# A change to a kernel

A Trainium2 kernel in raw Bass. Each change is traced through the code before it is run; then its result is given, and at the end why.

## The inputs

From the reference program:

~~~python
D_MODEL = 1024
BATCH = 1
SEQ = 512
DEPTH = 1
N_META = 16
BLOCK = 128
PAD = BLOCK - N_META
CHUNK = 64
HG_HEADS = D_MODEL // 128
HG_DK = 128
HG_DV = 128
HG_KDIM = HG_HEADS * HG_DK
HG_WIDTH = HG_HEADS * HG_DV
DA_HEADS = D_MODEL // 128
DA_D = 64
DA_WIDTH = DA_HEADS * 2 * DA_D
ROPE_DIM = DA_D // 4
ROPE_THETA = 500000.0
EPS = 1e-6
PROJ_SIZES = (HG_KDIM, HG_KDIM, HG_WIDTH, HG_WIDTH,
              DA_WIDTH, DA_WIDTH, DA_WIDTH, DA_WIDTH, D_MODEL, D_MODEL)
PROJ_WIDTH = sum(PROJ_SIZES)
kernel_name = "hgrn2_diffattn_gated_hybrid"
_drawn_inputs = setup_inputs
def setup_inputs(seed: int = 0) -> dict:
    key = jax.random.key(seed)
    ks = jax.random.split(key, 14)
    f32 = jnp.float32
    nrm = lambda k, shape, s: jax.random.normal(k, shape, f32) * s
    return {
        "x": nrm(ks[0], (BATCH, SEQ, D_MODEL), 1.0),
        "meta_tokens": nrm(ks[1], (N_META, D_MODEL), 1.0),
        "norm_g": 1.0 + nrm(ks[2], (DEPTH, D_MODEL), 0.02),
        "w_in": nrm(ks[3], (DEPTH, D_MODEL, PROJ_WIDTH), D_MODEL ** -0.5),
        "hg_lb_logits": nrm(ks[4], (DEPTH + 1, HG_KDIM), 0.5),
        "hg_norm_g": 1.0 + nrm(ks[5], (DEPTH, HG_DV), 0.02),
        "da_lambda": nrm(ks[6], (DEPTH, 4, DA_D), 0.1),
        "da_norm_g": 1.0 + nrm(ks[7], (DEPTH, 2 * DA_D), 0.02),
        "w_branch_a": nrm(ks[8], (DEPTH, HG_WIDTH, D_MODEL), HG_WIDTH ** -0.5),
        "w_branch_b": nrm(ks[9], (DEPTH, DA_WIDTH, D_MODEL), DA_WIDTH ** -0.5),
        "w_out": nrm(ks[10], (DEPTH, D_MODEL, D_MODEL), D_MODEL ** -0.5),
        "final_g": 1.0 + nrm(ks[11], (D_MODEL,), 0.02),
    }
def setup_inputs(seed=0):
    import zlib
    import numpy as np
    out = dict(_drawn_inputs(seed))
    spreads = {}
    factors = {'norm_g': 3.44, 'hg_norm_g': 8.0, 'da_norm_g': 8.0, 'final_g': 2.827}
    for name, (base, spread) in spreads.items():
        noise = np.random.default_rng([zlib.crc32(name.encode()), seed]).standard_normal(out[name].shape)
        drawn = base * np.exp(spread * noise) if base else spread * noise
        out[name] = __import__('jax').numpy.asarray(drawn.astype(out[name].dtype))
    for name, factor in factors.items():
        out[name] = (out[name] * factor).astype(out[name].dtype)
    return out
~~~

## The kernel

This version passes the check below. Parts that the changes do not touch are left out, as marked.

~~~python
import numpy as np
import concourse.bass as bass
from concourse import mybir
F32 = mybir.dt.float32
F32R = mybir.dt.float32r
BF16 = mybir.dt.bfloat16
U32 = mybir.dt.uint32
ALU = mybir.AluOpType
ACT = mybir.ActivationFunctionType
AX = mybir.AxisListType
P = 128
D = 1024
SEQ = 512
META = 16
TOK = META + SEQ
KT = D // P
HEADS = D // P
CH = SEQ // P
NT = CH + 1
EPS = 1e-6
LAM_INIT = 0.2
DA_D = 64
SCALE = DA_D ** -0.5
ROPE_DIM = DA_D // 4
ROPE_THETA = 500000.0
NEG = -1e30
LEVELS = [1 << i for i in range(7)]
MASKED = 6
X_ORDER = (0, 1, CH, 2, 3)
HQ, HF, HI, HZ, AQ, AK, AV, AZ, GA, GB = (i * D for i in range(10))
UNIT = 1024
SLOTS = 4
RAW = 2
SECTIONS = 8
COLS = (HF, HQ, AK, AQ, HI, HZ, AV, AZ)
AHEAD = 4
T0 = SECTIONS * HEADS
T_UNITS = 4 * KT
O0 = T0 + T_UNITS
ALL_UNITS = O0 + 8
HG_STEPS = ["diag", "l1", "l2", "l4", "l8", "l16", "l32", "l64", "keys", "values", "sums", "out", "turn"]
AT_STEPS = ["s0", "s1", "values", "t0", "s2", "a0", "t1", "a1", "t2", "s3", "a2", "t3", "a3", "turn"]
HG, AT = len(HG_STEPS), len(AT_STEPS)
HG_AT = dict(zip(HG_STEPS, (3, 6, 9, 12, 15, 18, 21, 24, 27, 29, 32, 35, 40)))
AT_AT = dict(zip(AT_STEPS, (20, 25, 28, 30, 31, 33, 36, 38, 42, 44, 46, 51, 54, 60)))
# ... lines 46 to 65 left out
def build(nc, x, meta_tokens, norm_g, w_in, lb_logits, hg_norm_g, da_lambda, da_norm_g,
# ... lines 67 to 73 left out
    def at(name, shape, dt, offset):
        size = int(np.prod(shape[1:])) * (2 if dt == BF16 else 4)
        return nc.alloc_sbuf_tensor_at(name, shape, dt, offset=offset), offset + (size + 31) // 32 * 32
    base = 16512
    uT_hi, o = at("uT_hi", [P, KT, TOK], F32R, base)
    uT_lo, o = at("uT_lo", [P, KT, TOK], F32R, o)
    w_raw, o = at("w_raw", [P, RAW, UNIT], F32, o)
    w_hi, o = at("w_hi", [P, SLOTS, UNIT], F32R, o)
    w_lo, o = at("w_lo", [P, SLOTS, UNIT], F32R, o)
    region_o = o
    x_in, o2 = at("x_in", [P, NT, D], F32, region_o)
# ... lines 85 to 102 left out
    aa, o = at("aa", [P, CH, P], F32, o)
    tg, _ = at("tg", [P, 4, SEQ], F32, region_w)
    region_m = o
    kk, o = at("kk", [P, TOK], F32, o)
# ... lines 107 to 144 left out
    def cols(n):
        taken[0] += n
        return small[:, taken[0] - n:taken[0]]
# ... lines 148 to 152 left out
    ps = nc.alloc_psum_tensor("ps", [P, 8, 512], F32)
    def bank(i):
        return ps[:, i, :]
    B_HG, B_S, B_T, B_A = 3, 4, 6, 7
    PAIR = ps[:, 0:2, 0:TOK // 2]
# ... lines 158 to 161 left out
    xres_loaded, stored = sem("xres_loaded"), sem("stored")
    w_loaded = [sem(f"w_loaded{i}") for i in range(RAW)]
    slot_free = sem("slot_free")
    hi_ready, lo_ready, w_used = sem("hi_ready"), sem("lo_ready"), sem("w_used")
# ... lines 166 to 183 left out
    o_done, o_taken, o_sq, o_own, o_ms, o_rstd, y_ready = (sem(n) for n in (
        "o_done", "o_taken", "o_sq", "o_own", "o_ms", "o_rstd", "y_ready"))
    def convert_hi(act, u, slot, loads):
        act.wait_ge(w_loaded[slot % RAW], 16 * loads)
        if not isinstance(u, int) or u >= SLOTS:
            act.wait_ge(w_used, u - SLOTS + 1)
        act.activation(w_hi[:, slot, :], w_raw[:, slot % RAW, :], ACT.Copy).then_inc(hi_ready, 1)
    def convert_lo(eng, u, slot):
        eng.wait_ge(hi_ready, u + 1)
        eng.tensor_tensor(w_lo[:, slot, :], w_raw[:, slot % RAW, :], w_hi[:, slot, :].bitcast(F32),
                          ALU.subtract).then_inc(lo_ready, 1)
    def hg(h, step):
        return HG * (h + 1) + HG_STEPS.index(step) + 1
    def atn(h, step):
        return AT * (h + 1) + AT_STEPS.index(step) + 1
    def n_keys(b):
        return META + (b + 1) * P
    block = nc.Block()
    with block:
        @block.sync
        def _(sp):
            def load(u, slot, src):
                if not isinstance(u, int):
                    sp.wait_ge(lo_ready, u - RAW + 1)
                    sp.sem_inc(slot_free, 1)
                elif u >= RAW:
                    sp.wait_ge(lo_ready, u - RAW + 1)
                slot = slot % RAW
                sp.dma_start(w_raw[:, slot, :].rearrange("p (k n) -> p k n", k=src.shape[1]), src) \
                    .then_inc(w_loaded[slot], 16)
            def section(h, s, u, slot):
                load(u, slot, w_in[:, :, bass.ds(h * P + COLS[s], P)])
# ... lines 216 to 232 left out
            with sp.Fori(0, HEADS - 1) as h:
                for p in range(SECTIONS):
                    section(h if p < 4 else h + 1, (p + 4) % 8, SECTIONS * h + AHEAD + p, p % 4)
            for p in range(SECTIONS - AHEAD):
                section(HEADS - 1, AHEAD + p, T0 - 4 + p, p)
            for d in range(2):
                for j, col in enumerate((GA, GB)):
                    load(T0 + 2 * d + j, 2 * d + j, w_in[:, :, col + d * P:col + (d + 1) * P])
            for d in range(2):
                for j, w in enumerate((w_branch_a, w_branch_b)):
                    load(T0 + 4 + 2 * d + j, 2 * d + j, w[:, :, d * P:(d + 1) * P])
            with sp.Fori(0, KT // 2 - 1) as i:
                for dd in range(2):
                    u = T0 + 8 + 8 * i + 4 * dd
                    at_d = i * (2 * P) + (2 + dd) * P
                    load(u, 0, w_in[:, :, bass.ds(at_d + GA, P)])
                    load(u + 1, 1, w_in[:, :, bass.ds(at_d + GB, P)])
                    load(u + 2, 2, w_branch_a[:, :, bass.ds(at_d, P)])
                    load(u + 3, 3, w_branch_b[:, :, bass.ds(at_d, P)])
            for c in range(4):
                load(O0 + c, c, w_out[:, 2 * c:2 * c + 2, 0:512])
            sp.wait_ge(w_used, O0 - 2)
            for i in range(CH):
                sp.dma_start(x_res[:, i, :], x[i * P:(i + 1) * P, :]).then_inc(xres_loaded, 16)
            sp.dma_start(g_fin[:, :], final_g.rearrange("(a n) -> a n", a=1).to_broadcast([P, D])) \
                .then_inc(xres_loaded, 16)
            for c in range(4):
                load(O0 + 4 + c, c, w_out[:, 2 * c:2 * c + 2, 512:1024])
            for i in range(CH):
                sp.wait_ge(y_ready, i + 1)
# ... lines 263 to 280 left out
        def _(pe):
            def three(dst, w, rhs, start, stop):
                pe.matmul(dst, w[0], rhs[0], start=start, stop=False, skip_group_check=True)
                pe.matmul(dst, w[0], rhs[1], start=False, stop=False, skip_group_check=True)
                return pe.matmul(dst, w[1], rhs[0], start=False, stop=stop, skip_group_check=True)
# ... lines 286 to 316 left out
            def merge_gate(i, ks):
                n = T0 + i
                if ks[0] == 0:
                    pe.wait_ge(lo_ready, n + 1)
                    pe.wait_ge(sec_taken, n - 1)
                for k in ks:
                    w = tuple(a[:, i, k * P:(k + 1) * P] for a in (w_hi, w_lo))
                    rhs = tuple(a[:, k, META:TOK] for a in (uT_hi, uT_lo))
                    last = three(bank(0 if i % 2 == 0 else 2), w, rhs, k == 0, k == KT - 1)
                if ks[-1] == KT - 1:
                    last.then_inc(w_used, 1)
            def half_section(s, half):
                n = (TOK if s == 0 else SEQ) // 2
                dst = PAIR[:, half, :] if s == 0 else bank(2)[:, half * n:(half + 1) * n]
                at_t = half * n + TOK - 2 * n
                pe.wait_ge(lo_ready, s + 1)
                pe.wait_ge(u_ready_lo, (3, NT)[half])
                for k in range(KT):
                    last = three(dst, tuple(a[:, s, k * P:(k + 1) * P] for a in (w_hi, w_lo)),
                                 tuple(a[:, k, at_t:at_t + n] for a in (uT_hi, uT_lo)), k == 0, k == KT - 1)
                if half == 1:
                    last.then_inc(w_used, 1)
# ... lines 339 to 353 left out
            def level(h, e):
# ... lines 355 to 362 left out
                if e == 7:
                    pe.wait_ge(sec_taken, SECTIONS * h + 5)
                    pe.transpose(dst[0:META, 256:256 + P], vT_a[:, 0:META], ident[:, :])
                for c in range(CH):
# ... lines 367 to 380 left out
            def keys_token_major(h):
                pe.wait_ge(lvl_ready, 7 * h + 7)
                pe.wait_ge(lvl_taken, 8 * h + 8)
                for c in range(CH - 1):
                    pe.transpose(bank(B_HG)[:, c * P:(c + 1) * P],
                                 kk[:, META + c * P:META + (c + 1) * P], ident[:, :])
                pe.transpose(bank(B_HG)[0:META, (CH - 1) * P:], kk[:, 0:META], ident[:, :]).then_inc(hg_done, 1)
            def values_token_major(vT, b, done):
                for c in range(CH):
                    mm = pe.transpose(bank(b)[:, c * P:(c + 1) * P],
                                      vT[:, META + c * P:META + (c + 1) * P], ident[:, :])
                mm.then_inc(done, 1)
            def state_sums(h):
                pe.wait_ge(va_ready, h + 1)
                g = bank(B_HG)
                for c in range(CH - 1):
                    pe.matmul(g[:, (c + 1) * P:(c + 2) * P], k_tok[:, c, :], v_a[:, c, :], start=True, stop=True)
                pe.matmul(g[:, 0:P], k_tok[0:META, CH - 1, :], v_a[0:META, CH, :], start=True, stop=True) \
                    .then_inc(hg_done, 1)
            def outputs(h):
                pe.wait_ge(st_ready, h + 1)
                for c in range(CH):
                    dst = bank(B_HG)[:, c * P:(c + 1) * P]
                    pe.matmul(dst, aa[:, c, :], v_a[:, c, :], start=True, stop=False)
                    mm = pe.matmul(dst, qq[:, c * P:(c + 1) * P], st[:, c, :], start=False, stop=True)
                mm.then_inc(hg_done, 1)
            def turn(h, branch, b, done):
                pe.wait_ge(on_ready, 2 * h + 1 + branch)
                for c in range(CH):
                    mm = pe.transpose(bank(b)[:, c * P:(c + 1) * P], on[:, c, :], ident[:, :])
                mm.then_inc(done, 1)
# ... lines 412 to 422 left out
                def meta(comp):
                    return three(bank(B_T)[:, comp * META:(comp + 1) * META],
                                 tuple(a[half[comp], q_b] for a in (qT_hi, qT_lo)),
                                 tuple(a[half[comp], 0:META] for a in (kT_hi, kT_lo)), True, True)
# ... lines 427 to 452 left out
            def attend(h, b):
                pe.wait_ge(pT_ready, 4 * h + b + 1)
                dst = bank(B_A)[:, b * P:(b + 1) * P]
                for j in range(b + 1):
                    three(dst, (pT_hi[:, j, :], pT_lo[:, j, :]), (vb_hi[:, j, :], vb_lo[:, j, :]), j == 0, False)
                three(dst, (pT_hi[0:META, CH, :], pT_lo[0:META, CH, :]),
                      (vb_hi[0:META, CH, :], vb_lo[0:META, CH, :]), False, True).then_inc(at_done, 1)
            def head(h, last):
                for t in range(SECTIONS * KT):
                    p, g = t // KT, t % KT
                    if p < SECTIONS - AHEAD or not last:
                        groups(SECTIONS * h + AHEAD + p, (p + AHEAD) % SECTIONS, p % SLOTS, [g])
                    else:
                        merge_gate(p - 4, [g])
# ... lines 467 to 474 left out
                    if t == AT_AT["values"]:
                        pe.wait_ge(sec_taken, SECTIONS * h + 7)
                        pe.wait_ge(og_ready, 2 * h + 2)
                        values_token_major(vT_b, B_T, at_done)
# ... lines 479 to 499 left out
            def product(u, slot, rhs, dst):
                pe.wait_ge(lo_ready, u + 1)
                for k in range(KT):
                    w = tuple(a[:, slot, k * P:(k + 1) * P] for a in (w_hi, w_lo))
                    last = three(dst, w, tuple(a[:, k, :] for a in rhs), k == 0, k == KT - 1)
                last.then_inc(w_used, 1)
            u_x = tuple(a[:, :, META:TOK] for a in (uT_hi, uT_lo))
            branches = (oa_hi, oa_lo), (ob_hi, ob_lo)
            pe.wait_ge(sec_taken, T0 + 4)
            pe.wait_ge(oglo_ready, 2 * HEADS)
            for d in range(2):
                for j in range(2):
                    product(T0 + 4 + 2 * d + j, 2 * d + j, branches[j], bank(4 * d + 2 + j))
            with pe.Fori(0, KT // 2 - 1) as i:
                for dd in range(2):
                    u = T0 + 8 + 8 * i + 4 * dd
                    for j in range(2):
                        pe.wait_ge(gate_taken, 4 * i + 2 * dd + j + 1)
                        product(u + j, j, u_x, bank(4 * dd + j))
                    for j in range(2):
                        pe.wait_ge(y_taken, 4 * i + 2 * dd + j + 1)
                        product(u + 2 + j, 2 + j, branches[j], bank(4 * dd + 2 + j))
            pe.wait_ge(y_taken, 2 * KT - 2)
            for j in range(2):
                for c in range(4):
                    pe.wait_ge(lo_ready, O0 + 4 * j + c + 1)
                    if j == 1 and c == 0:
                        pe.wait_ge(y_taken, 2 * KT)
# ... lines 528 to 538 left out
        def _(act):
# ... lines 540 to 543 left out
            act.activation(warm, half_neg, ACT.Square)
            act.sem_inc(og_ready, 2)
            act.sem_inc(hg_done, HG)
            act.sem_inc(at_done, AT)
            act.sem_inc(gate_ready, 2)
            act.sem_inc(oghi_ready, 2)
            act.sem_inc(gate_taken, 4)
            def square_x(n):
                i = X_ORDER[n]
                m = P if i < CH else META
                act.wait_ge(*((x_loaded[i], 16) if i < CH else (meta_in, 16)))
                if n > 0:
                    act.wait_ge(x_squared, n)
                act.activation(x_sq[0:m, :], x_in[0:m, i, :], ACT.Square, accum_out=ss[0:m, i:i + 1]) \
                    .then_inc(x_squared, 1)
            def turned_x(n):
                i = X_ORDER[n]
                act.wait_ge(x_turned, n + 1)
                if i == CH:
                    act.activation(uT_hi[:, :, 0:META], bank(3)[:, 0:KT * META].rearrange("p (k t) -> p k t", k=KT),
                                   ACT.Copy).then_inc(u_ready_hi, 1)
                    return
                for g in range(2):
                    ins = act.activation(uT_hi[:, 4 * g:4 * g + 4, META + i * P:META + (i + 1) * P],
                                         bank(4 + 2 * (i % 2) + g).rearrange("p (k t) -> p k t", k=4), ACT.Copy)
                ins.then_inc(u_ready_hi, 1)
            square_x(0)
            square_x(1)
            square_x(2)
            turned_x(0)
            square_x(3)
            convert_hi(act, 0, 0, 1)
            turned_x(1)
            square_x(4)
            turned_x(2)
            turned_x(3)
            convert_hi(act, 1, 1, 1)
            turned_x(4)
            convert_hi(act, 2, 2, 2)
            act.wait_ge(v_pre, 4)
            act.activation(lam2, lam2, ACT.Exp).then_inc(a_pre, 1)
            act.wait_ge(v_pre, 7)
            act.activation(e_0, e_0, ACT.Exp).then_inc(a_pre, 1)
            act.activation(e_1, e_1, ACT.Exp).then_inc(a_pre, 1)
            def take(h, s):
                act.wait_ge(w_used, SECTIONS * h + s + 1)
                first = isinstance(h, int) and h == 0
                pair = lambda t: t.rearrange("p (b t) -> p b t", b=2)
                if s == 0:
                    act.wait_ge(hg_done, hg(h - 1, "keys"))
                    act.activation(pair(kk[:, :]), PAIR, ACT.Tanh, scale=0.5).then_inc(sec_taken, 1)
                elif s == 1:
                    act.wait_ge(hg_done, hg(h - 1, "diag"))
                    act.activation(q_raw[:, :], bank(2), ACT.Copy).then_inc(sec_taken, 1)
                elif s == 2:
                    act.wait_ge(at_done, atn(h - 1, "a3"))
                    act.activation(pair(kT[:, :]), PAIR, ACT.Copy).then_inc(sec_taken, 1)
                elif s == 3:
                    act.wait_ge(at_done, atn(h - 1, "a3"))
                    act.activation(qT[:, :], bank(2), ACT.Copy).then_inc(sec_taken, 1)
                elif s == 4:
                    act.wait_ge(hg_done, hg(h - 1, "values"))
                    act.activation(pair(vT_a[:, :]), PAIR, ACT.Copy).then_inc(sec_taken, 1)
                elif s == 6:
                    act.wait_ge(at_done, atn(h - 1, "t0"))
                    act.activation(pair(vT_b[:, :]), PAIR, ACT.Copy).then_inc(sec_taken, 1)
                else:
                    act.wait_ge(gate_ready, 2 * h + (2 if s == 5 else 3))
                    act.activation(th_z[:, :], bank(2), ACT.Tanh, scale=0.5)
                    act.activation(z_g[:, :], bank(2), ACT.Copy, scale=(gain_a if s == 5 else gain_b)) \
                        .then_inc(sec_taken, 1)
            for n in range(AHEAD):
                convert_hi(act, n + 3, (n + 3) % SLOTS, (n + 3) // RAW + 1)
                if n > 0:
                    take(0, n - 1)
            def square(h, branch, b, done, step):
                act.wait_ge(done, step)
                act.activation(sq[:, :, :].rearrange("p c d -> p (c d)"), bank(b), ACT.Square) \
                    .then_inc(o_squared, 1)
            def exps(h, b):
                act.wait_ge(nb_ready, 4 * h + b + 1)
                act.wait_ge(at_done, atn(h - 1, f"t{b + 2}") if b < 2 else atn(h, f"t{b - 2}"))
                n = n_keys(b)
                for comp in range(2):
                    e = (e1, e2)[comp][:, b % 2, :]
                    if b < CH - 1:
                        ins = act.activation(e[:, 0:n], bank(B_S + comp)[:, 0:n], ACT.Exp, bias=nb[:, comp:comp + 1],
                                             scale=SCALE, accum_out=lsum[:, comp:comp + 1])
                    else:
                        act.activation(e[:, 0:META], bank(B_T)[:, comp * META:(comp + 1) * META], ACT.Exp,
                                       bias=nb[:, comp:comp + 1], scale=SCALE, accum_out=lsum2[:, comp:comp + 1])
                        ins = act.activation(e[:, META:n], bank(B_S + comp), ACT.Exp, bias=nb[:, comp:comp + 1],
                                             scale=SCALE, accum_out=lsum[:, comp:comp + 1])
                    ins.then_inc(exp_done, 1)
            def probs_out(h, b):
                act.wait_ge(at_done, atn(h, f"t{b}"))
                if b == 0:
                    act.activation(vb_hi[0:META, CH, :], bank(B_T)[0:META, 256:256 + P], ACT.Copy)
                act.activation(pT_hi[:, 0:b + 1, :].rearrange("p j q -> p (j q)"), bank(B_T)[:, 0:(b + 1) * P],
                               ACT.Copy)
                act.activation(pT_hi[0:META, CH, :], bank(B_T if b < CH - 1 else B_A)[0:META, 3 * P:], ACT.Copy) \
                    .then_inc(pThi_ready, 1)
            def values_out(h, b, v, done, step, ready):
                act.wait_ge(done, step)
                act.activation(v[:, 0:CH, :].rearrange("p c d -> p (c d)"), bank(b), ACT.Copy).then_inc(ready, 1)
            def rotated_hi(h, n):
                act.wait_ge(rotated, 2 * h + n + 1)
                act.activation((kT_hi, qT_hi)[n][:, :], (kT, qT)[n][:, :], ACT.Copy).then_inc(rothi_ready, 1)
            def split_hi(h, branch):
                act.wait_ge(og_ready, 2 * h + 3 + branch)
                act.activation((oa_hi, ob_hi)[branch][:, bass.ds(h, 1), :].rearrange("p a t -> p (a t)"),
                               og[:, :], ACT.Copy).then_inc(oghi_ready, 1)
            def head(h, last):
                def period(p):
                    if p == 0:
                        take(h, 3)
                    elif p <= SECTIONS - AHEAD:
                        take(h, p + 3)
                    elif not last:
                        take(h + 1, p - 5)
                    else:
                        gate_out(p - 5)
                    u = SECTIONS * h + 7 + p
                    convert_hi(act, u, (7 + p) % SLOTS, SECTIONS // RAW * h + (7 + p) // RAW + 1)
                period(0)
                rotated_hi(h, 0)
                period(1)
                period(2)
                rotated_hi(h, 1)
                exps(h, 0)
                period(3)
                act.wait_ge(hg_done, hg(h, "keys"))
                act.activation(k_tok[:, 0:CH - 1, :].rearrange("p c d -> p (c d)"), bank(B_HG)[:, 0:(CH - 1) * P],
                               ACT.Copy)
                act.activation(k_tok[0:META, CH - 1, :], bank(B_HG)[0:META, (CH - 1) * P:], ACT.Copy) \
                    .then_inc(ktok_ready, 1)
                exps(h, 1)
                values_out(h, B_T, vb_hi, at_done, atn(h, "values"), vbhi_ready)
                values_out(h, B_HG, v_a, hg_done, hg(h, "values"), va_ready)
                probs_out(h, 0)
                period(4)
                exps(h, 2)
                square(h, 0, B_HG, hg_done, hg(h, "out"))
                probs_out(h, 1)
                period(5)
                probs_out(h, 2)
                split_hi(h, 0)
                exps(h, 3)
                period(6)
                probs_out(h, 3)
                square(h, 1, B_A, at_done, atn(h, "a3"))
                period(7)
                split_hi(h, 1)
            def gate_out(i):
                act.wait_ge(w_used, T0 + i + 1)
                if i == 0:
                    act.wait_ge(on_ready, 2 * HEADS - 1)
                act.activation(tg[:, i, :], bank(0 if i % 2 == 0 else 2), ACT.Tanh, scale=0.5) \
                    .then_inc(sec_taken, 1)
            with act.Fori(0, HEADS - 1) as h:
                head(h, False)
            head(HEADS - 1, True)
            gate_out(3)
            def merge_hi(d):
                act.wait_ge(m_sum, d + 1)
                act.activation(m_hi[:, bass.ds(d, 1), :].rearrange("p a t -> p (a t)"), t_m[:, 0, :], ACT.Copy,
                               scale=0.5).then_inc(mhi_ready, 1)
            def ahead(u, at_u, loads):
                convert_hi(act, u, at_u % SLOTS, loads)
            for u in range(T0 + 7, T0 + 9):
                ahead(u, u, u // RAW + 1)
            merge_hi(0)
            for u in range(T0 + 9, T0 + 11):
                ahead(u, u, u // RAW + 1)
            merge_hi(1)
            with act.Fori(0, KT // 2 - 1) as i:
                for dd in range(2):
                    for j in range(4):
                        at_u = T0 + 11 + 4 * dd + j
                        ahead(8 * i + at_u, at_u, 8 // RAW * i + at_u // RAW + 1)
                        if j in (1, 2):
                            g = j - 1
                            act.wait_ge(w_used, T0 + 8 * i + 8 + 4 * dd + g + 1)
                            act.wait_ge(y_taken, 4 * i + 2 * dd + 2 + g + 1)
                            act.activation(t_gate[:, g, :], bank(4 * dd + g), ACT.Tanh, scale=0.5) \
                                .then_inc(gate_taken, 1)
                    merge_hi(2 * i + 2 + dd)
            for u in range(O0 + 3, ALL_UNITS):
                ahead(u, u, u // RAW + 1)
            for j in range(2):
                for t in range(CH):
                    act.wait_ge(o_taken, CH * j + t + 1)
                    if j + t > 0:
                        act.wait_ge(o_sq, CH * j + t)
                    act.activation(y_sq[:, :], y_out[:, t, 512 * j:512 * (j + 1)], ACT.Square,
                                   accum_out=(ss, ss2)[j][:, t:t + 1]).then_inc(o_sq, 1)
        @block.vector
        def _(dve):
            own = [0]
            def pre(ins):
                own[0] += 1
                ins.then_inc(v_pre, 1)
                return own[0]
            def norm_x(n):
                i = X_ORDER[n]
                m = P if i < CH else META
                dve.wait_ge(x_rstd, n + 1)
                if n == 0:
                    dve.wait_ge(norm_in, 16)
                dve.scalar_tensor_tensor(x_in[0:m, i, :], x_in[0:m, i, :], rstd[0:m, i:i + 1], g_in[0:m, :],
                                         ALU.mult, ALU.mult).then_inc(x_normed, 1)
            def mean_x(n):
                i = X_ORDER[n]
                m = P if i < CH else META
                dve.wait_ge(x_squared, n + 1)
                dve.tensor_scalar(ms[0:m, i:i + 1], ss[0:m, i:i + 1], 1.0 / D, EPS, ALU.mult, ALU.add) \
                    .then_inc(x_ms, 1)
            def turned_x(n):
                i = X_ORDER[n]
                dve.wait_ge(u_ready_hi, n + 1)
                if i == CH:
                    dve.tensor_tensor(uT_lo[:, :, 0:META], bank(3)[:, 0:KT * META].rearrange("p (k t) -> p k t", k=KT),
                                      uT_hi[:, :, 0:META].bitcast(F32), ALU.subtract).then_inc(u_ready_lo, 1)
                    return
                for g in range(2):
                    lo, hi = (a[:, 4 * g:4 * g + 4, META + i * P:META + (i + 1) * P] for a in (uT_lo, uT_hi))
                    ins = dve.tensor_tensor(lo, bank(4 + 2 * (i % 2) + g).rearrange("p (k t) -> p k t", k=4),
                                            hi.bitcast(F32), ALU.subtract)
                ins.then_inc(u_ready_lo, 1)
            mean_x(0)
            norm_x(0)
            mean_x(1)
            norm_x(1)
            mean_x(2)
            turned_x(0)
            norm_x(2)
            mean_x(3)
            dve.wait_ge(pe_pre, 1)
            pre(dve.tensor_copy(lbt, bank(3)[:, 256:256 + 2 * HEADS + 2]))
            turned_x(1)
            norm_x(3)
            mean_x(4)
            convert_lo(dve, 0, 0)
            turned_x(2)
            norm_x(4)
            turned_x(3)
            convert_lo(dve, 1, 1)
            turned_x(4)
            convert_lo(dve, 2, 2)
            dve.wait_ge(tables_in, 64)
            pre(dve.tensor_copy(bias_bf[:, :], bias_in[:, :]))
            pre(dve.tensor_tensor(lam_pr[:, :, :], lam_in[:, 0:4:2, :], lam_in[:, 1:4:2, :], ALU.mult))
            dve.wait_ge(v_pre, 3)
            pre(dve.tensor_reduce(lam2, lam_pr[:, :, :], AX.X, ALU.add))
            pre(dve.tensor_tensor(e_m, lbt[:, 0:HEADS], lbt[:, HEADS:2 * HEADS], ALU.max))
            dve.wait_ge(v_pre, 5)
            pre(dve.tensor_tensor(e_0, lbt[:, 0:HEADS], e_m, ALU.subtract))
            pre(dve.tensor_tensor(e_1, lbt[:, HEADS:2 * HEADS], e_m, ALU.subtract))
            pre(dve.tensor_copy(ident_bf[:, :], ident[:, :]))
            pre(dve.tensor_scalar(gain_a, lbt[:, 16:17], 0.5, None, ALU.mult))
            pre(dve.tensor_scalar(gain_b, lbt[:, 17:18], 0.5 * (1.0 - LAM_INIT), None, ALU.mult))
            dve.wait_ge(a_pre, 1)
            n = pre(dve.tensor_tensor(neg_lam, lam2[:, 1:2], lam2[:, 0:1], ALU.subtract))
            dve.wait_ge(v_pre, n)
            pre(dve.tensor_scalar(neg_lam, neg_lam, LAM_INIT, None, ALU.subtract))
            dve.wait_ge(a_pre, 3)
            n = pre(dve.tensor_tensor(e_1, e_0, e_1, ALU.add))
            dve.wait_ge(v_pre, n)
            n = pre(dve.reciprocal(e_m, e_1))
            dve.wait_ge(v_pre, n)
            n = pre(dve.tensor_tensor(e_1, e_0, e_m, ALU.mult))
            dve.wait_ge(v_pre, n)
            pre(dve.tensor_scalar(f_mul, e_1, -0.5, 0.5, ALU.mult, ALU.add))
            n = pre(dve.tensor_scalar(f_neg, e_1, 0.5, -0.5, ALU.mult, ALU.add))
            dve.wait_ge(v_pre, n)
            n = pre(dve.tensor_tensor(f_add, e_1, f_mul, ALU.add))
            dve.wait_ge(v_pre, n)
            for n in range(AHEAD):
                convert_lo(dve, n + 3, (n + 3) % SLOTS)
            t_of, at_ = {1: f[:, :]}, 0
            for m in (2, 4, 8, 16, 32, 64, 128):
                n = TOK // m if m <= META else SEQ // m
                t_of[m] = tt[:, at_:at_ + n]
                at_ += n
            OWN = 48
            def head(h):
                count = [0]
                def chained():
                    dve.wait_ge(dve_own, OWN * h + count[0])
                def mark(ins):
                    count[0] += 1
                    ins.then_inc(dve_own, 1)
                def chain(ins):
                    mark(ins)
                    chained()
                def conv(p):
                    convert_lo(dve, SECTIONS * h + 7 + p, (7 + p) % SLOTS)
                def gate(branch):
                    dve.wait_ge(sec_taken, SECTIONS * h + 6 + 2 * branch)
                    dve.scalar_tensor_tensor((gate_a, gate_b)[branch][:, :], th_z[:, :], 1.0, z_g[:, :], ALU.add,
                                             ALU.mult).then_inc(gate_ready, 1)
                def next_level(m):
                    e = LEVELS.index(m) + 1
                    if m > 1:
                        chained()
                    dve.wait_ge(lvl_taken, 8 * h + e)
                    dve.wait_ge(hg_done, hg(h, f"l{m}"))
                    if m < META:
                        kv = kk[:, :].rearrange("p (b two m) -> p b two m", two=2, m=m)
                        tk = t_of[m].rearrange("p (b two) -> p b two", two=2)
                        tq = tk[:, META // (2 * m):, :]
                    else:
                        kv = kk[:, META:].rearrange("p (b two m) -> p b two m", two=2, m=m)
                        t = t_of[m][:, 1:] if m == META else t_of[m]
                        tk = tq = t.rearrange("p (b two) -> p b two", two=2)
                    qv = qq[:, :].rearrange("p (b two m) -> p b two m", two=2, m=m)
                    nk, nq = kv.shape[1], qv.shape[1]
                    dve.tensor_tensor(kv[:, :, 0, :], kv[:, :, 0, :],
                                      tk[:, :, 1:2].to_broadcast([P, nk, m]), ALU.mult)
                    dve.tensor_tensor(qv[:, :, 1, :], qv[:, :, 1, :],
                                      tq[:, :, 0:1].to_broadcast([P, nq, m]), ALU.mult).then_inc(lvl_ready, 1)
                    mark(dve.tensor_tensor(t_of[2 * m], tk[:, :, 0], tk[:, :, 1], ALU.mult))
                def take_level(e):
                    src = bank(B_HG)
                    if e == 0:
                        dve.wait_ge(hg_done, hg(h, "diag"))
                        dve.tensor_tensor(aa[:, :, :], src.rearrange("p (c t) -> p c t", c=CH),
                                          ident[:, :].rearrange("p (a t) -> p a t", a=1).to_broadcast([P, CH, P]),
                                          ALU.mult).then_inc(lvl_taken, 1)
                    elif e <= MASKED:
                        m = LEVELS[e - 1]
                        for c in range(CH):
                            dst = aa[:, c, :].rearrange("p (b two m) -> p b two m", two=2, m=m)[:, :, 1, :]
                            ins = dve.copy_predicated(
                                dst, masks[:, e - 1, :].rearrange("p (b m) -> p b m", m=m),
# ... lines 879 to 885 left out
                def step_level(e):
                    next_level(LEVELS[e - 1])
                    take_level(e)
                def norm(branch, b):
                    dve.wait_ge(o_squared, 2 * h + branch + 1)
                    chain(dve.tensor_reduce(ss[:, 0:CH], sq[:, :, :], AX.X, ALU.add))
                    dve.tensor_scalar(ms[:, 0:CH], ss[:, 0:CH], 1.0 / P, EPS, ALU.mult, ALU.add) \
                        .then_inc(ms_ready, 1)
                    dve.wait_ge(rstd_ready, 2 * h + branch + 1)
                    r = rstd[:, 0:CH].rearrange("p (c a) -> p c a", a=1).to_broadcast([P, CH, P])
                    dve.tensor_tensor(on[:, :, :], bank(b).rearrange("p (c d) -> p c d", c=CH), r,
                                      ALU.mult).then_inc(on_ready, 1)
                def gated(branch):
                    dve.wait_ge(*((hg_done, hg(h, "turn")) if branch == 0 else (at_done, atn(h, "turn"))))
                    dve.wait_ge(oghi_ready, 2 * h + branch + 2)
                    dve.tensor_tensor(og[:, :], bank((B_HG, B_T)[branch]), (gate_a, gate_b)[branch][:, :], ALU.mult) \
                        .then_inc(og_ready, 1)
                def split_lo(branch):
                    hi, lo = ((oa_hi, oa_lo), (ob_hi, ob_lo))[branch]
                    dve.wait_ge(oghi_ready, 2 * h + branch + 3)
                    at_h = bass.ds(h, 1)
                    dve.tensor_tensor(lo[:, at_h, :].rearrange("p a t -> p (a t)"), og[:, :],
                                      hi[:, at_h, :].rearrange("p a t -> p (a t)").bitcast(F32), ALU.subtract) \
                        .then_inc(oglo_ready, 1)
                def swap_pairs(t):
                    swap = [i + 8 if i < 8 else i - 8 if i < 16 else i for i in range(32)]
                    mark(dve.stream_shuffle(shuf[:, 0:t.shape[1]], t, swap))
                def turn_pairs(t, lo):
                    n = t.shape[1]
                    chained()
                    dve.tensor_tensor(t, t, rope[:, 0, lo:lo + n], ALU.mult)
                    mark(dve.tensor_tensor(shuf[:, 0:n], shuf[:, 0:n], rope[:, 1, lo:lo + n], ALU.mult))
                def add_pairs(t):
                    chained()
                    return dve.tensor_tensor(t, t, shuf[:, 0:t.shape[1]], ALU.add)
                def rotated_lo(n):
                    dve.wait_ge(rothi_ready, 2 * h + n + 1)
                    return dve.tensor_tensor((kT_lo, qT_lo)[n][:, :], (kT, qT)[n][:, :],
                                             (kT_hi, qT_hi)[n][:, :].bitcast(F32), ALU.subtract)
                def values_lo():
                    dve.wait_ge(vbhi_ready, h + 1)
                    dve.tensor_tensor(vb_lo[:, 0:CH, :], bank(B_T).rearrange("p (c d) -> p c d", c=CH),
                                      vb_hi[:, 0:CH, :].bitcast(F32), ALU.subtract).then_inc(vblo_ready, 1)
                def probs_lo(b):
                    dve.wait_ge(pThi_ready, 4 * h + b + 1)
                    t = bank(B_T)
                    if b == 0:
                        dve.tensor_tensor(vb_lo[0:META, CH, :], t[0:META, 256:256 + P],
                                          vb_hi[0:META, CH, :].bitcast(F32), ALU.subtract)
                    dve.tensor_tensor(pT_lo[:, 0:b + 1, :], t[:, 0:(b + 1) * P].rearrange("p (j q) -> p j q", q=P),
                                      pT_hi[:, 0:b + 1, :].bitcast(F32), ALU.subtract)
                    dve.tensor_tensor(pT_lo[0:META, CH, :], bank(B_T if b < CH - 1 else B_A)[0:META, 3 * P:],
                                      pT_hi[0:META, CH, :].bitcast(F32), ALU.subtract).then_inc(pT_ready, 1)
                def row_max(b):
                    n = min(n_keys(b), 512)
                    dve.wait_ge(at_done, atn(h, f"s{b}"))
                    if b == CH - 1:
                        dve.tensor_reduce(mx2, bank(B_T)[:, 0:2 * META].rearrange("p (c n) -> p c n", c=2), AX.X,
                                          ALU.max)
                    chain(dve.tensor_reduce(mx, ps[:, B_S:B_S + 2, 0:n], AX.X, ALU.max))
                    if b == CH - 1:
                        chain(dve.tensor_tensor(mx, mx, mx2, ALU.max))
                    dve.tensor_scalar(nb, mx, -SCALE, None, ALU.mult).then_inc(nb_ready, 1)
                def probs(b):
                    n = n_keys(b)
                    a1, a2 = e1[:, b % 2, 0:n], e2[:, b % 2, 0:n]
                    dve.wait_ge(exp_done, 8 * h + 2 * b + 2)
                    if b == CH - 1:
                        chain(dve.tensor_tensor(lsum, lsum, lsum2, ALU.add))
                    chain(dve.reciprocal(rl, lsum))
                    dve.tensor_tensor(rl[:, 1:2], rl[:, 1:2], neg_lam, ALU.mult)
                    chain(dve.tensor_scalar(a1, a1, rl[:, 0:1], None, ALU.mult))
                    dve.scalar_tensor_tensor(a1, a2, rl[:, 1:2], a1, ALU.mult, ALU.add).then_inc(p_ready, 1)
                hcol = bass.ds(h, 1)
                dve.wait_ge(sec_taken, SECTIONS * h + 2)
                dve.wait_ge(hg_done, hg(h - 1, "out"))
                dve.tensor_scalar(f[:, :], kk[:, :], f_mul[:, hcol], f_add[:, hcol], ALU.mult, ALU.add)
                chain(dve.tensor_scalar(kk[:, :], kk[:, :], f_neg[:, hcol], f_mul[:, hcol], ALU.mult, ALU.add))
                dve.tensor_tensor(qq[:, :], q_raw[:, :], f[:, META:], ALU.mult).then_inc(k_ready, 1)
                dve.wait_ge(sec_taken, SECTIONS * h + 3)
                conv(0)
                swap_pairs(kT[:, :])
                take_level(0)
                turn_pairs(kT[:, :], 0)
                dve.wait_ge(sec_taken, SECTIONS * h + 4)
                step_level(1)
                add_pairs(kT[:, :]).then_inc(rotated, 1)
                step_level(2)
                rotated_lo(0)
                swap_pairs(qT[:, :])
                step_level(3)
                turn_pairs(qT[:, :], META)
                step_level(4)
                add_pairs(qT[:, :]).then_inc(rotated, 1)
                step_level(5)
                rotated_lo(1).then_inc(rope_ready, 1)
                step_level(6)
                row_max(0)
                probs(0)
                step_level(7)
                conv(1)
                row_max(1)
                values_lo()
                conv(2)
                probs_lo(0)
                probs(1)
                gate(0)
                dve.wait_ge(hg_done, hg(h, "sums"))
                chain(dve.tensor_copy(st[:, 0, :], bank(B_HG)[:, 0:P]))
                for c in range(CH - 1):
                    ins = dve.scalar_tensor_tensor(st[:, c + 1, :], st[:, c, :], t_of[128][:, c:c + 1],
                                                   bank(B_HG)[:, (c + 1) * P:(c + 2) * P], ALU.mult, ALU.add)
                    if c < CH - 2:
                        chain(ins)
                    else:
                        ins.then_inc(st_ready, 1)
                row_max(2)
                norm(0, B_HG)
                probs_lo(1)
                probs(2)
                conv(3)
                conv(4)
                gated(0)
                gate(1)
                probs_lo(2)
                row_max(3)
                split_lo(0)
                conv(5)
                probs(3)
                conv(6)
                probs_lo(3)
                norm(1, B_A)
                conv(7)
                gated(1)
                split_lo(1)
                assert count[0] <= OWN, count
                if count[0] < OWN:
                    dve.sem_inc(dve_own, OWN - count[0])
            with dve.Fori(0, HEADS - 1) as h:
                head(h)
            head(HEADS - 1)
            def merge(d, last_u, gates, banks):
                dve.wait_ge(mlo_ready, d) if not isinstance(d, int) or d > 0 else None
                for b in range(2):
                    dve.wait_ge(w_used, last_u + b)
                    dve.scalar_tensor_tensor(t_m[:, b, :], gates[:, b, :], 1.0, bank(banks + b),
                                             ALU.add, ALU.mult).then_inc(y_taken, 1)
                dve.wait_ge(y_taken, 2 * d + 2)
                dve.tensor_tensor(t_m[:, 0, :], t_m[:, 0, :], t_m[:, 1, :], ALU.add).then_inc(m_sum, 1)
            def merge_lo(d):
                dve.wait_ge(mhi_ready, d + 1)
                at_d = bass.ds(d, 1)
                dve.scalar_tensor_tensor(m_lo[:, at_d, :].rearrange("p a t -> p (a t)"), t_m[:, 0, :], 0.5,
                                         m_hi[:, at_d, :].rearrange("p a t -> p (a t)").bitcast(F32),
                                         ALU.mult, ALU.subtract).then_inc(mlo_ready, 1)
            convert_lo(dve, T0 + 7, (T0 + 7) % SLOTS)
            convert_lo(dve, T0 + 8, (T0 + 8) % SLOTS)
            merge(0, T0 + 5, tg[:, 0:2, :], 2)
            convert_lo(dve, T0 + 9, (T0 + 9) % SLOTS)
            merge_lo(0)
            convert_lo(dve, T0 + 10, (T0 + 10) % SLOTS)
            merge(1, T0 + 7, tg[:, 2:4, :], 6)
            merge_lo(1)
            with dve.Fori(0, KT // 2 - 1) as i:
                for dd in range(2):
                    for j in range(4):
                        at_u = T0 + 11 + 4 * dd + j
                        convert_lo(dve, 8 * i + at_u, at_u % SLOTS)
                    dve.wait_ge(gate_taken, 4 * i + 2 * dd + 6)
                    merge(2 * i + 2 + dd, T0 + 8 * i + 8 + 4 * dd + 3, t_gate, 4 * dd + 2)
                    merge_lo(2 * i + 2 + dd)
            for u in range(O0 + 3, ALL_UNITS):
                convert_lo(dve, u, u % SLOTS)
            dve.wait_ge(xres_loaded, 16 * (CH + 1))
            def add_x(j, t):
                if t < CH - 1:
                    dve.wait_ge(o_done, (CH - 1) * j + t + 1)
                else:
                    dve.wait_ge(w_used, O0 + 4 * j + 4)
                dve.tensor_tensor(y_out[:, t, 512 * j:512 * (j + 1)], bank(4 * j + t),
                                  x_res[:, t, 512 * j:512 * (j + 1)], ALU.add).then_inc(o_taken, 1)
            def mean(t):
                dve.wait_ge(o_sq, CH + t + 1)
                dve.tensor_tensor(ss[:, t:t + 1], ss[:, t:t + 1], ss2[:, t:t + 1], ALU.add).then_inc(o_own, 1)
                dve.wait_ge(o_own, t + 1)
                dve.tensor_scalar(ms[:, t:t + 1], ss[:, t:t + 1], 1.0 / D, EPS, ALU.mult, ALU.add).then_inc(o_ms, 1)
            def finish(t):
                dve.wait_ge(o_rstd, t + 1)
                dve.scalar_tensor_tensor(y_out[:, t, :], y_out[:, t, :], rstd[:, t:t + 1], g_fin[:, :], ALU.mult,
                                         ALU.mult).then_inc(y_ready, 1)
            for t in range(CH):
                add_x(0, t)
            for t in range(CH):
                add_x(1, t)
                if t > 0:
                    mean(t - 1)
                if t > 1:
                    finish(t - 2)
            mean(CH - 1)
            finish(CH - 2)
            finish(CH - 1)
_INS = ["x", "meta_tokens", "norm_g", "w_in", "hg_lb_logits", "hg_norm_g", "da_lambda", "da_norm_g",
        "w_branch_a", "w_branch_b", "w_out", "final_g"]
def kernel(**inputs):
    import concourse.bacc as bacc
    from concourse.bass_utils import run_bass_kernel_spmd as run
    nc = bacc.Bacc("TRN2", target_bir_lowering=False, num_devices=1)
    arrays, args = {}, []
    laid = {n: np.ascontiguousarray(inputs[n]) for n in _INS}
    laid.update(constants())
    for name, a in laid.items():
        arrays[f"in_{name}"] = a
        args.append(nc.dram_tensor(f"in_{name}", a.shape, mybir.dt.from_np(a.dtype), kind="ExternalInput").ap())
    args.append(nc.dram_tensor("out_0", (1, SEQ, D), F32, kind="ExternalOutput").ap())
# ... lines 1100 to 1103 left out
~~~

## The check

Each version is built for the chip and then run in the instruction-level simulator with its race detector on. The run must end, and the outputs must be finite and agree with the reference within bounds. A version can fail by a data race, a semaphore race, a deadlock, NaN or inf, wrong values, a read of memory that it has not written, or a refusal by the build. The simulator fills memory that was never written with NaN and refuses most reads of bytes that still belong to an earlier tile.

## Change 1, to the kernel above

~~~diff
--- before.py
+++ after.py
@@ -579,7 +579,6 @@
             turned_x(3)
             convert_hi(act, 1, 1, 1)
             turned_x(4)
-            convert_hi(act, 2, 2, 2)
             act.wait_ge(v_pre, 4)
             act.activation(lam2, lam2, ACT.Exp).then_inc(a_pre, 1)
             act.wait_ge(v_pre, 7)
@@ -613,7 +612,7 @@
                     act.activation(z_g[:, :], bank(2), ACT.Copy, scale=(gain_a if s == 5 else gain_b)) \
                         .then_inc(sec_taken, 1)
             for n in range(AHEAD):
-                convert_hi(act, n + 3, (n + 3) % SLOTS, (n + 3) // RAW + 1)
+                convert_hi(act, n + 2, (n + 2) % SLOTS, (n + 2) // RAW + 1)
                 if n > 0:
                     take(0, n - 1)
             def square(h, branch, b, done, step):
@@ -663,8 +662,8 @@
                         take(h + 1, p - 5)
                     else:
                         gate_out(p - 5)
-                    u = SECTIONS * h + 7 + p
-                    convert_hi(act, u, (7 + p) % SLOTS, SECTIONS // RAW * h + (7 + p) // RAW + 1)
+                    u = SECTIONS * h + 6 + p
+                    convert_hi(act, u, (6 + p) % SLOTS, SECTIONS // RAW * h + (6 + p) // RAW + 1)
                 period(0)
                 rotated_hi(h, 0)
                 period(1)
@@ -710,16 +709,16 @@
                                scale=0.5).then_inc(mhi_ready, 1)
             def ahead(u, at_u, loads):
                 convert_hi(act, u, at_u % SLOTS, loads)
-            for u in range(T0 + 7, T0 + 9):
+            for u in range(T0 + 6, T0 + 8):
                 ahead(u, u, u // RAW + 1)
             merge_hi(0)
-            for u in range(T0 + 9, T0 + 11):
+            for u in range(T0 + 8, T0 + 10):
                 ahead(u, u, u // RAW + 1)
             merge_hi(1)
             with act.Fori(0, KT // 2 - 1) as i:
                 for dd in range(2):
                     for j in range(4):
-                        at_u = T0 + 11 + 4 * dd + j
+                        at_u = T0 + 10 + 4 * dd + j
                         ahead(8 * i + at_u, at_u, 8 // RAW * i + at_u // RAW + 1)
                         if j in (1, 2):
                             g = j - 1
@@ -728,7 +727,7 @@
                             act.activation(t_gate[:, g, :], bank(4 * dd + g), ACT.Tanh, scale=0.5) \
                                 .then_inc(gate_taken, 1)
                     merge_hi(2 * i + 2 + dd)
-            for u in range(O0 + 3, ALL_UNITS):
+            for u in range(O0 + 2, ALL_UNITS):
                 ahead(u, u, u // RAW + 1)
             for j in range(2):
                 for t in range(CH):
@@ -789,7 +788,6 @@
             turned_x(3)
             convert_lo(dve, 1, 1)
             turned_x(4)
-            convert_lo(dve, 2, 2)
             dve.wait_ge(tables_in, 64)
             pre(dve.tensor_copy(bias_bf[:, :], bias_in[:, :]))
             pre(dve.tensor_tensor(lam_pr[:, :, :], lam_in[:, 0:4:2, :], lam_in[:, 1:4:2, :], ALU.mult))
@@ -819,7 +817,7 @@
             n = pre(dve.tensor_tensor(f_add, e_1, f_mul, ALU.add))
             dve.wait_ge(v_pre, n)
             for n in range(AHEAD):
-                convert_lo(dve, n + 3, (n + 3) % SLOTS)
+                convert_lo(dve, n + 2, (n + 2) % SLOTS)
             t_of, at_ = {1: f[:, :]}, 0
             for m in (2, 4, 8, 16, 32, 64, 128):
                 n = TOK // m if m <= META else SEQ // m
@@ -837,7 +835,7 @@
                     mark(ins)
                     chained()
                 def conv(p):
-                    convert_lo(dve, SECTIONS * h + 7 + p, (7 + p) % SLOTS)
+                    convert_lo(dve, SECTIONS * h + 6 + p, (6 + p) % SLOTS)
                 def gate(branch):
                     dve.wait_ge(sec_taken, SECTIONS * h + 6 + 2 * branch)
                     dve.scalar_tensor_tensor((gate_a, gate_b)[branch][:, :], th_z[:, :], 1.0, z_g[:, :], ALU.add,
@@ -1038,23 +1036,23 @@
                 dve.scalar_tensor_tensor(m_lo[:, at_d, :].rearrange("p a t -> p (a t)"), t_m[:, 0, :], 0.5,
                                          m_hi[:, at_d, :].rearrange("p a t -> p (a t)").bitcast(F32),
                                          ALU.mult, ALU.subtract).then_inc(mlo_ready, 1)
+            convert_lo(dve, T0 + 6, (T0 + 6) % SLOTS)
             convert_lo(dve, T0 + 7, (T0 + 7) % SLOTS)
+            merge(0, T0 + 5, tg[:, 0:2, :], 2)
             convert_lo(dve, T0 + 8, (T0 + 8) % SLOTS)
-            merge(0, T0 + 5, tg[:, 0:2, :], 2)
+            merge_lo(0)
             convert_lo(dve, T0 + 9, (T0 + 9) % SLOTS)
-            merge_lo(0)
-            convert_lo(dve, T0 + 10, (T0 + 10) % SLOTS)
             merge(1, T0 + 7, tg[:, 2:4, :], 6)
             merge_lo(1)
             with dve.Fori(0, KT // 2 - 1) as i:
                 for dd in range(2):
                     for j in range(4):
-                        at_u = T0 + 11 + 4 * dd + j
+                        at_u = T0 + 10 + 4 * dd + j
                         convert_lo(dve, 8 * i + at_u, at_u % SLOTS)
                     dve.wait_ge(gate_taken, 4 * i + 2 * dd + 6)
                     merge(2 * i + 2 + dd, T0 + 8 * i + 8 + 4 * dd + 3, t_gate, 4 * dd + 2)
                     merge_lo(2 * i + 2 + dd)
-            for u in range(O0 + 3, ALL_UNITS):
+            for u in range(O0 + 2, ALL_UNITS):
                 convert_lo(dve, u, u % SLOTS)
             dve.wait_ge(xres_loaded, 16 * (CH + 1))
             def add_x(j, t):
~~~

### Trace

1. Hunks in order.
 - ACT prologue: the conversion of unit 2 into `w_hi` slot 2 is removed.
 - ACT `AHEAD` loop: units 3..6 become 2..5, with slots and load counts following.
 - ACT `period(p)`: unit `8h+7+p` becomes `8h+6+p`.
 - ACT tail: the ranges become T0+6..T0+7 and T0+8..T0+9, the loop base T0+10, and the final range starts at O0+2.
 - DVE prologue: the `w_lo` conversion of unit 2 is removed, and the `AHEAD` loop covers 2..5.
 - DVE `conv(p)`: unit `8h+6+p`.
 - DVE tail: the same shift by one, with one conversion fewer between the merges.
 - Touched: `w_hi`, `w_lo`, `w_raw`, `hi_ready`, `lo_ready`, `w_used`, `w_loaded`, `slot_free`. No bank or shape changes.

2. Is every unit still converted once and in order? The prologue gives 0, 1, then 2..5. Head 0 gives 6..13, head 1 gives 14..21, and head 7 gives 62..69. With T0 = 64 that ends at T0+5. The tail gives T0+6..T0+9. The loop gives T0+10..T0+17 at i=0, T0+18..T0+25 at i=1 and T0+26..T0+33 at i=2. O0 = T0+32, so the loop ends at O0+1, and the final range is O0+2..O0+7. ACT and DVE cover the same sequence, so the counts `hi_ready >= u+1` and `lo_ready >= u+1` keep naming the right unit.

3. Do slots and load counts follow? For unit 8h+6+p the slot is (6+p)%4, and 8h is a multiple of 4. Loads are 4h+(6+p)//2+1: at h=0, p=0 this is 4, the fourth load of raw slot 0 (units 0, 2, 4, 6). At h=7, p=7 it is 28+6+1 = 35; unit 69 is number 69//2+1 = 35 of raw slot 1. The tail at i=1, first unit T0+18 = 82: 4+74//2+1 = 42, and 82//2+1 = 42. Both agree.

4. Is any `w_hi` slot overwritten early? `convert_hi` waits `w_used >= u-3`, so the PE's last read of unit u-4 has completed. `convert_lo` follows through `hi_ready`, and SP's refill of a raw slot waits `lo_ready >= u-1`. These waits carry u itself, so the shift loosens none of them. What remains is progress: each conversion now runs one place later in each engine's program relative to the PE's consumption.

5. Which conversion does each PE section need? `head` calls `groups(SECTIONS * h + AHEAD + p, ...)`, unit 8h+4+p, starting at t = 8p. Formerly unit 8h+4+p was conv(p-3); now it is conv(p-2). The sections starting at t = 16, 24, 32, 40, 48, 56 need conv(0), conv(1), conv(2), conv(3), conv(4), conv(5). The body of `groups` is left out; `half_section`, `merge_gate` and `product` all wait `lo_ready` for their unit before the first matmul. A section must read `w_lo` of its own unit, so the passing kernel needs the same wait there.

6. What stands before each conv in the DVE program? conv(0) follows `sec_taken >= 8h+3`. It needs ACT period(0), whose `take(h, 3)` waits `w_used >= 8h+4` and `at_done` of the previous head's a3. None of this needs t >= 16 of the current head, so the section at t=16 is served.

7. conv(1) needs a closer look. The DVE order after conv(0) is `step_level(1)` to `step_level(6)`, `row_max(0)`, `probs(0)`, `step_level(7)`, `conv(1)`. `step_level(7)` calls `next_level(64)`, because LEVELS[6] = 64. That runs `dve.wait_ge(hg_done, hg(h, f"l{m}"))` with m = 64. For h=0, `hg(0, "l64")` = 13+7+1 = 21, while ACT primes `hg_done` with HG = 13. So eight PE steps of this head must have completed: diag, l1, l2, l4, l8, l16, l32, l64.

8. When does the PE issue l64? `HG_AT` zips the steps with (3, 6, 9, 12, 15, 18, 21, 24, ...), so l64 is at t = 24. In `head`, the iteration first runs `groups(...)` or `merge_gate(...)`; step dispatch comes below it (lines 467 to 474 left out, followed by the printed `if t == AT_AT["values"]`). At t = 24, p = 3 and g = 0, so `groups(8h+7, 7, 3, [0])` comes first and needs `lo_ready >= 8h+8`.

9. Who supplies `lo_ready` 8 at h=0? The conversions of units 0..5 give 6 and conv(0), unit 6, gives 7. The eighth is unit 7, conv(1), on DVE. ACT can do the high half in period(1), so `hi_ready` is no obstacle. DVE cannot reach conv(1), since it stands at `hg_done >= 21`. With l32 at t = 21 done, `hg_done` is 20. The PE cannot issue l64 because its in-order stream stands at the group of unit 7. Each waits for the other.

10. Does another increment break the cycle? The remaining printed `hg_done` increments come from later PE steps (keys at 27, values at 29 and so on), behind the same group. ACT adds only the initial HG. `lo_ready` increments come only from `convert_lo`, and every call is on DVE. In the old code unit 7 was conv(0), ahead of all levels, and conv(1) made unit 8 for t = 32, eight groups after l64. The removed distance was what kept this wait acyclic.

11. Remaining places, briefly. conv(2) follows `values_lo`, fed by the step at t=28, before its use at 32. conv(3) follows `probs_lo(1)`, t1 at 36, before 40. conv(4) has the same predecessors and is used at 48. conv(5) follows `gated(0)` at 40, t2 at 42 and s3 at 44, used at 56; by `AT_AT` order all precede it. In the tail, DVE merge(0) needs units T0+4 and T0+5, already converted. ACT's j=1 and j=2 gate waits need units T0+8 and T0+9 at i=0, also converted. Only the section at t=24 closes a cycle.

12. Weighing: coverage, slots and raw counts stay consistent, so neither stale data nor an ambiguous wait comes first. Head 0 is expected to stop at t=24 on every schedule, PE on `lo_ready >= 8` and DVE on `hg_done >= 21`, with ACT and SP halting behind them. The only residual doubt is the left-out `groups` body and dispatch lines. The forecast is a deadlock in the first head.

Verdict before the run: it deadlocks (chance of passing: 4 in 100).

### Result

The version deadlocked.

~~~text
DeadlockException: Deadlock detected!
simulate(): machine quiescent with 11 timeline(s) still parked — deadlock:
  Core 0: DVE waits for PE, PE waits for DVE.
  The program has branches, so an instruction said to be still to come may never run.
  Core 0: DVE is stuck at I-3024 (TensorTensor, kernel.py:859): hg_done (Sem133) is 20 and must be >= 21. PE I-659 (Matmult, kernel.py:370) adds 1 on each pass of its loop, and PE is stuck in that loop at I-829; 25 more instructions would add to it.
  Core 0: PE is stuck at I-829 (EventSemaphore, just before kernel.py:283): lo_ready (Sem115) is 7 and must be >= 8. DVE I-2873 (TensorTensor, kernel.py:193) adds 1 on each pass of its loop, and DVE is stuck in that loop at I-3024; 33 more instructions would add to it.
  Core 0: SP is stuck at I-191 (EventSemaphore, just before kernel.py:212): lo_ready (Sem115) is 7 and must be >= 8. DVE I-2873 (TensorTensor, kernel.py:193) adds 1 on each pass of its loop, and DVE is stuck in that loop at I-
~~~

## Trying a fix

Steps 7 to 10 already found it: DVE at line 859 has `hg_done` 20 of 21, PE has `lo_ready` 7 of 8. The message is cut inside the SP entry. `conv(1)` must precede `step_level(7)`; after `probs(0)` its inputs need only PE steps before t = 24.

~~~diff
--- before.py
+++ after.py
@@ -981,6 +981,6 @@
                 row_max(0)
                 probs(0)
+                conv(1)
                 step_level(7)
-                conv(1)
                 row_max(1)
                 values_lo()
~~~

Before `conv(1)`, DVE now needs l32 at t = 21 and s0 at t = 20, so unit 8h+7 is ready for t = 24 and l64 can follow. ACT converts its high half in `period(1)`, before `exps(h, 0)`. No count or slot changes. The later conversions and the tail recount without a cycle; the left-out waits, such as those in `groups`, remain the main risk, and they make a pass likely rather than certain. Chance of passing: 90 in 100.

The patched version passed the check.

The run confirms the repair in the simulator; it was not run on a chip. The patch cures the fault and keeps the whole shift: only `conv(1)` and `step_level(7)` change places. "`conv(1)` must precede `step_level(7)`" is too strong: an `HG_AT` entry of 22 or 23 for l64, after l32 at 21, should also open this cycle, though this is untested and the dispatch lines are left out. The printed code shows no second place to mend.

## Why change 1 failed

Each engine runs its program in order, so before it makes an output, a producer must not wait for a consumer step that lies behind the consumer's own wait for that output. The rule comes from the code and the message. Before the change, `conv(0)` supplied unit 8h+7 ahead of every level. A chip would hang too (not run): the Trainium skill's page on debugging hangs names an unsatisfiable set of semaphore waits as a cause.

The trace in hindsight. The forecast was right, and for the real cause; steps 7 to 9 decided it. Step 1 is false in "one conversion fewer between the merges": the old code has two between `merge(0, ...)` and `merge(1, ...)` (T0+9, T0+10), and the new code also has two (T0+8, T0+9). Steps 5, 8 and 12 rested on the left-out body of `groups` and the dispatch lines. The result settles that doubt for t = 24, since PE is parked on `lo_ready` 8 just before the matmuls of `three` while `hg_done` is still 20, so l64 has not run. The patched version's pass supports step 11, which found no other cycle.

To carry over. When a conversion stream is shifted against its consumer, set each conversion's place in the producer's program beside the latest consumer step that the producer waits for before it, directly or through another engine, and check that this step is issued before the consumer first needs the converted unit.
